# Splitting the second layer's input-projection weights into high and low parts ahead of time, through a DRAM scratch tile, and fetching them ready-made in the planned mixer

A Trainium2 kernel in Tile, reviewed for correctness before it was run.

## The reference

~~~python
import math
import jax, jax.numpy as jnp
from jax import lax
import numpy as np
D_MODEL = 1024
BATCH = 1
SEQ = 512
DEPTH = 2
N_META = 16
Q_BLOCK = 128
GROUP_HEAD_DIM = 64
D_MIX = D_MODEL
ATTN_HEADS = 8
ATTN_HEAD_DIM = 64
D_ATTN = ATTN_HEADS * ATTN_HEAD_DIM
D_CONV = D_MIX // 4
D_SC = D_MIX - D_ATTN - D_CONV
CONV_KERNEL = 31
SC_KERNEL = 3
D_FF = 2816
FFN_KERNEL = 3
RMS_EPS = 1e-6
LN_EPS = 1e-5
IN_SPLITS = (D_ATTN, D_ATTN, D_ATTN, ATTN_HEADS,
             D_CONV, D_CONV,
             D_SC, D_SC, D_SC)
D_IN = sum(IN_SPLITS)
NEG_INF = -1e30
kernel_name = "hymba_style_fox_conformer_shortconv_hybrid"
def rms_norm(x, g):
    xf = x.astype(jnp.float32)
    y = xf * lax.rsqrt(jnp.mean(xf * xf, axis=-1, keepdims=True) + RMS_EPS)
    return (y * g.astype(jnp.float32)).astype(x.dtype)
def head_rms_norm(y, g):
    b, l, d = y.shape
    yf = y.astype(jnp.float32).reshape(b, l, d // GROUP_HEAD_DIM, GROUP_HEAD_DIM)
    yf = yf * lax.rsqrt(jnp.mean(yf * yf, axis=-1, keepdims=True) + RMS_EPS)
    return (yf.reshape(b, l, d) * g.astype(jnp.float32)).astype(y.dtype)
def layer_norm(x, g, b):
    xf = x.astype(jnp.float32)
    mu = jnp.mean(xf, axis=-1, keepdims=True)
    var = jnp.mean(jnp.square(xf - mu), axis=-1, keepdims=True)
    y = (xf - mu) * lax.rsqrt(var + LN_EPS)
    return (y * g.astype(jnp.float32) + b.astype(jnp.float32)).astype(x.dtype)
def causal_depthwise_conv(x, w):
    k, c = w.shape
    return lax.conv_general_dilated(
        x, w[:, None, :].astype(x.dtype), window_strides=(1,),
        padding=[(k - 1, 0)], dimension_numbers=("NWC", "WIO", "NWC"),
        feature_group_count=c)
def forgetting_attention(q, k, v, log_f):
    L = q.shape[1]
    scale = ATTN_HEAD_DIM ** -0.5
    F = jnp.cumsum(log_f, axis=1).transpose(0, 2, 1)
    def attend(start, end):
        qb = q[:, start:end]
        s = jnp.einsum("bqhd,bkhd->bhqk", qb, k[:, :end],
                       preferred_element_type=jnp.float32) * scale
        s = s + F[:, :, start:end, None] - F[:, :, None, :end]
        mask = jnp.arange(start, end)[:, None] >= jnp.arange(end)[None, :]
        s = jnp.where(mask, s, NEG_INF)
        p = jax.nn.softmax(s, axis=-1)
        return jnp.einsum("bhqk,bkhd->bqhd", p.astype(v.dtype), v[:, :end])
    outs = [attend(0, N_META)]
    for i in range((L - N_META) // Q_BLOCK):
        start = N_META + i * Q_BLOCK
        outs.append(attend(start, start + Q_BLOCK))
    return jnp.concatenate(outs, axis=1)
def mixer_sublayer(h, pre_g, post_g, w_in, b_forget, a_dw_w, a_dw_b, a_ln_g,
                   a_ln_b, a_pw_w, sc_conv_w, head_g, w_out):
    bsz, L, _ = h.shape
    u = rms_norm(h, pre_g)
    z = jnp.einsum("bld,de->ble", u, w_in)
    idx = np.cumsum(IN_SPLITS)[:-1].tolist()
    q, k, v, f_logit, a_val, a_gate, sc_b, sc_c, sc_x = jnp.split(z, idx, axis=-1)
    log_f = jax.nn.log_sigmoid((f_logit + b_forget).astype(jnp.float32))
    hs = (bsz, L, ATTN_HEADS, ATTN_HEAD_DIM)
    y_attn = forgetting_attention(q.reshape(hs), k.reshape(hs), v.reshape(hs), log_f)
    y_attn = y_attn.reshape(bsz, L, D_ATTN)
    a = a_val * jax.nn.sigmoid(a_gate)
    a = causal_depthwise_conv(a, a_dw_w) + a_dw_b
    a = jax.nn.silu(layer_norm(a, a_ln_g, a_ln_b))
    y_conv = jnp.einsum("blc,ce->ble", a, a_pw_w)
    y_sc = sc_b * causal_depthwise_conv(sc_c * sc_x, sc_conv_w)
    y = jnp.concatenate([y_attn, y_conv, y_sc], axis=-1)
    y = jnp.einsum("ble,ed->bld", head_rms_norm(y, head_g), w_out)
    return h + rms_norm(y, post_g)
def ffn_sublayer(h, pre_g, post_g, w_up, conv_w, w_down):
    u = rms_norm(h, pre_g)
    z = jnp.einsum("bld,df->blf", u, w_up)
    z = causal_depthwise_conv(z, conv_w)
    g, up = jnp.split(z, 2, axis=-1)
    y = jnp.einsum("blf,fd->bld", jax.nn.silu(g) * up, w_down)
    return h + rms_norm(y, post_g)
def setup_inputs(seed: int = 0) -> dict:
    key = jax.random.key(seed)
    ks = jax.random.split(key, 20)
    f32 = jnp.float32
    def nrm(k, shape, scale):
        return jax.random.normal(k, shape, f32) * scale
    def gain(k, shape):
        return 1.0 + 0.05 * jax.random.normal(k, shape, f32)
    x = jax.random.normal(ks[0], (BATCH, SEQ, D_MODEL), f32)
    meta_tokens = nrm(ks[1], (N_META, D_MODEL), 1.0)
    col_scale = np.ones((D_IN,), np.float32)
    f0 = 3 * D_ATTN
    col_scale[f0:f0 + ATTN_HEADS] = 0.1
    w_in = nrm(ks[2], (DEPTH, D_MODEL, D_IN), D_MODEL ** -0.5) * jnp.asarray(col_scale)
    b_forget = jax.random.uniform(ks[3], (DEPTH, ATTN_HEADS), f32, 3.0, 6.0)
    return {
        "x": x,
        "meta_tokens": meta_tokens,
        "mix_pre_g": gain(ks[4], (DEPTH, D_MODEL)),
        "mix_post_g": gain(ks[5], (DEPTH, D_MODEL)),
        "w_in": w_in,
        "b_forget": b_forget,
        "a_dw_w": nrm(ks[6], (DEPTH, CONV_KERNEL, D_CONV), CONV_KERNEL ** -0.5),
        "a_dw_b": nrm(ks[7], (DEPTH, D_CONV), 0.02),
        "a_ln_g": gain(ks[8], (DEPTH, D_CONV)),
        "a_ln_b": nrm(ks[9], (DEPTH, D_CONV), 0.02),
        "a_pw_w": nrm(ks[10], (DEPTH, D_CONV, D_CONV), D_CONV ** -0.5),
        "sc_conv_w": nrm(ks[11], (DEPTH, SC_KERNEL, D_SC), SC_KERNEL ** -0.5),
        "head_g": gain(ks[12], (DEPTH, D_MIX)),
        "w_out": nrm(ks[13], (DEPTH, D_MIX, D_MODEL), D_MIX ** -0.5),
        "ffn_pre_g": gain(ks[14], (DEPTH, D_MODEL)),
        "ffn_post_g": gain(ks[15], (DEPTH, D_MODEL)),
        "ffn_w_up": nrm(ks[16], (DEPTH, D_MODEL, 2 * D_FF), D_MODEL ** -0.5),
        "ffn_conv_w": nrm(ks[17], (DEPTH, FFN_KERNEL, 2 * D_FF), FFN_KERNEL ** -0.5),
        "ffn_w_down": nrm(ks[18], (DEPTH, D_FF, D_MODEL), D_FF ** -0.5),
    }
def reference(x, meta_tokens, mix_pre_g, mix_post_g, w_in, b_forget, a_dw_w,
              a_dw_b, a_ln_g, a_ln_b, a_pw_w, sc_conv_w, head_g, w_out,
              ffn_pre_g, ffn_post_g, ffn_w_up, ffn_conv_w, ffn_w_down):
    bsz = x.shape[0]
    meta = jnp.broadcast_to(meta_tokens[None].astype(x.dtype), (bsz, N_META, x.shape[-1]))
    h = jnp.concatenate([meta, x], axis=1)
    for l in range(DEPTH):
        h = mixer_sublayer(h, mix_pre_g[l], mix_post_g[l], w_in[l], b_forget[l],
                           a_dw_w[l], a_dw_b[l], a_ln_g[l], a_ln_b[l], a_pw_w[l],
                           sc_conv_w[l], head_g[l], w_out[l])
        h = ffn_sublayer(h, ffn_pre_g[l], ffn_post_g[l], ffn_w_up[l],
                         ffn_conv_w[l], ffn_w_down[l])
    return h[:, N_META:]
_drawn_inputs = setup_inputs
def setup_inputs(seed=0):
    import zlib
    import numpy as np
    out = dict(_drawn_inputs(seed))
    spreads = {}
    factors = {'a_ln_b': 4.381}
    for name, (base, spread) in spreads.items():
        noise = np.random.default_rng([zlib.crc32(name.encode()), seed]).standard_normal(out[name].shape)
        drawn = base * np.exp(spread * noise) if base else spread * noise
        out[name] = __import__('jax').numpy.asarray(drawn.astype(out[name].dtype))
    for name, factor in factors.items():
        out[name] = (out[name] * factor).astype(out[name].dtype)
    return out
~~~

## The kernel before

This version passed the check below.

Parts that the change does not touch are left out, as marked.

~~~python
from collections import deque
from contextlib import ExitStack
import concourse.bass as bass
import concourse.tile as tile
from concourse import mybir
from concourse._compat import with_exitstack
from concourse.masks import make_identity, make_upper_triangular
F32 = mybir.dt.float32
F32R = mybir.dt.float32r
BF16 = mybir.dt.bfloat16
AF = mybir.ActivationFunctionType
ALU = mybir.AluOpType
P = 128
D = 1024
KD = D // P
L = 528
N_META = 16
H = L // 2
DEPTH = 2
HEADS = 8
DH = 64
CK = 31
DFF = 2816
NF = DFF // P
PARTS = (8, 7, 7)
AHEAD = 2
CHUNK = 1056
WCHUNK = 1024
WIDE = 5
SPLIT = {"w_out": 4, "ffn_w_down": 6}
FIRST = {"w_out": 4, "ffn_w_down": 6}
RMS_EPS = 1e-6
LN_EPS = 1e-5
NEG = -1e30
APART = 2
NRS, NCS, APS = 1, 4, 0
GA = True
WP = 0
YE = YF = 9; YM = 4
WE = 0.5
NPT = 3
LATE = 6
WARM, WARM_US = 20, 5.6
_COLS = {}
# ... lines 45 to 50 left out
NPV = _n
NGAIN = _COLS["a_ln_b"]
C_Q, C_K, C_V, C_F, C_AV, C_AG, C_SB, C_SC, C_SX = 0, 512, 1024, 1536, 1544, 1800, 2056, 2312, 2568
def chunk_list():
    out = []
    for l in range(DEPTH):
        def win(*spans, k0=0, kn=KD):
            out.append(("w_in", l, k0, kn, spans))
# ... lines 59 to 61 left out
        for kind, j in mixer_steps():
# ... lines 63 to 70 left out
            elif kind in SC_COL:
                win((SC_COL[kind] + P * j, P))
            elif kind == "pw":
                out.append(("a_pw_w", l, 0, 2, [(0, 256)]))
        for m in range(KD):
            out.append(("w_out", l, 0, KD, [(P * m, P)]))
# ... lines 77 to 84 left out
    return out
def chunk_cols(c):
    return sum(n for _, n in c[4])
def wide_ids(chunks):
    out = set(range(1, FIRST["ffn_w_down"]))
    for i, c in enumerate(chunks):
        if c[0] == "w_out" or (c[0] == "ffn_w_down" and c[2] + c[3] == NF):
            m = c[4][0][0] // P
            if m > KD - SPLIT[c[0]]:
# ... lines 94 to 97 left out
SC_COL = {"sc_c": C_SC, "sc_x": C_SX, "sc_b": C_SB}
def mixer_steps():
    return [("sc_c", 0), ("sc_x", 0), ("v", 0), ("q", 0), ("k", 0), ("sc_b", 0), ("q", 1), ("k", 1), ("q", 2),
            ("k", 2), ("v", 1), ("q", 3), ("k", 3), ("sc_c", 1), ("pw", 0), ("sc_x", 1), ("sc_b", 1)]
class Tok:
    def __init__(self, time=None):
# ... lines 104 to 117 left out
class Ring:
    def __init__(self, bufs, taken=()):
        bufs = range(bufs) if isinstance(bufs, int) else bufs
        self.slots = deque(Slot() for _ in range(len(bufs) - len(taken)))
        for i, t in zip(bufs, self.slots):
            t.buf = i
            t.close()
        self.slots.extend(taken)
    def take(self, slot):
        slot.buf = self.slots.popleft().buf
        self.slots.append(slot)
class When:
# ... lines 130 to 135 left out
class Soonest:
# ... lines 137 to 139 left out
    def time(self):
        return min((t for w in self.waits if (t := w.time) is not None), default=None)
class Head:
    def __init__(self, ring):
        self.ring = ring
    @property
    def time(self):
        return self.ring.slots[0].time
class Flow:
    HOP = 0.06
    def __init__(self):
# ... lines 151 to 157 left out
        self.n = 0
    def op(self, eng, us, fn, after=(), prio=1, lat=0.0, takes=()):
        tok = Tok()
        self.n += 1
        waits = list(after) + [Head(r) for r, _ in takes]
        self.pend.setdefault(eng, []).append((prio, self.n, us, fn, waits, tok, lat, self.now, takes))
        self.free.setdefault(eng, 0.0)
        return tok
# ... lines 166 to 168 left out
    def thread(self, gen, first=False):
        self.threads.insert(0 if first else len(self.threads), [gen, [Tok(self.pe)]])
    def grab(self, ring, slot=None):
        while True:
            t = ring.slots[0].time
            if t is not None and t <= self.pe:
                slot = slot or Slot()
                ring.take(slot)
                return slot
            yield [Head(ring)]
    @staticmethod
    def ready(waits, least=0.0):
# ... lines 181 to 187 left out
    def settled(self):
        return all(t[0] in self.lasting for t in self.threads) and all(o[0] >= 2 for ops in self.pend.values() for o in ops)
    def run(self, stop=None):
        while True:
            if stop is not None and stop():
                return
            best = None
            for eng, ops in self.pend.items():
                can = [(r + self.HOP, o) for o in ops if (r := self.ready(o[4], o[7])) is not None]
                if can:
                    start = max(self.free[eng], min(r for r, _ in can))
                    o = min((o[0], r, o[1], o) for r, o in can if r <= start)[3]
                    if o[0] >= self.yields:
                        soon = [(r, q[0], q[1], q) for r, q in can if q[0] < o[0] - 0.5 and r < start + 0.6 * o[2]]
                        if soon:
                            start, _, _, o = min(soon)
                    if best is None or start < best[0]:
                        best = (start, eng, o)
            can = [(r, i) for i, t in enumerate(self.threads) if (r := self.ready(t[1])) is not None]
            if can:
                start = max(self.pe, min(r for r, _ in can))
                if best is None or start < best[0]:
                    best = (start, None, self.threads[min(i for r, i in can if r <= start)])
            if best is None:
                assert not self.threads and not any(self.pend.values()), "nothing can go on"
                return
            start, eng, o = best
            self.now = start
            if eng is not None:
                self.pend[eng].remove(o)
                _, _, us, fn, _, tok, lat, _, takes = o
                for r, slot in takes:
                    r.take(slot)
                fn()
                self.free[eng] = start + us
                tok.time = start + us + lat
                continue
            self.pe = max(self.pe, start)
# ... lines 226 to 244 left out
def tile_hybrid_trunk(ctx: ExitStack, tc: tile.TileContext, xT, wflat, pv_d, out):
    nc = tc.nc
    PSUM = bass.MemoryType.PSUM
    uid = [0]
    def T(pool, shape, dt, tag, bufs=None):
        uid[0] += 1
        kw = {} if bufs is None else {"bufs": bufs}
        return pool.tile(list(shape), dt, tag=tag, name=f"{tag}_{uid[0]}", **kw)
    const = ctx.enter_context(tc.tile_pool(name="const", bufs=1))
    keep = ctx.enter_context(tc.tile_pool(name="keep", bufs=1))
    wp = ctx.enter_context(tc.tile_pool(name="wp", bufs=3))
    PE, ACT = mybir.EngineType.PE, mybir.EngineType.Activation
    DVE, POOL = mybir.EngineType.DVE, mybir.EngineType.Pool
    psum = T(ctx.enter_context(tc.tile_pool(name="psum", bufs=1, space=PSUM)), [P, 8, 512], F32, "psum")
    pring = [None]
    PAIRS = (0, 5)
# ... lines 261 to 268 left out
    pvs = []
    for l in range(DEPTH):
        pv = T(const, [P, NPV], F32, f"pv{l}")
        (nc.gpsimd if l else nc.sync).dma_start(pv, pv_d[l])
        pg = T(const, [P, NGAIN], F32, f"pg{l}")
        nc.vector.tensor_scalar_mul(pg, pv[:, :NGAIN], -0.5)
# ... lines 275 to 302 left out
    EXPSET = "natural_log_exp_and_others"
    nc.scalar.preload_act_table_set(EXPSET)
    flow = Flow()
    uhi = T(keep, [P, KD, L], F32R, "uhi")
    ulo = T(keep, [P, KD, L], F32R, "ulo")
    rz0 = T(keep, [P, H], F32, "rz0")
    def half_sl(hf):
        return slice(H * hf, H * (hf + 1))
    def load_h(pool, src, prio=0):
        t = T(pool, [P, KD, L], F32, "h", 1)
        at = {(hf, k0): flow.op("sp", dma_us(2 * H), lambda k0=k0, hf=hf: nc.sync.dma_start(
            t[:, k0:k0 + 2, half_sl(hf)], src[:, k0:k0 + 2, half_sl(hf)]), prio=prio + 3 * hf, lat=dma_lat(2 * H))
            for hf in range(2) for k0 in range(0, KD, 2)}
        return t, at
    dram = ctx.enter_context(tc.tile_pool(name="dram", bufs=1, space=bass.MemoryType.DRAM))
    h_dram = T(dram, [P, KD, L], F32, "h_dram")
    g_dram = [T(dram, [2, HEADS, L], F32, f"g_dram{l}") for l in range(DEPTH)]
    chunks = chunk_list()
    offs = []
    o = 0
    for c in chunks:
        offs.append(o)
        o += P * c[3] * chunk_cols(c)
    ready = deque()
    wpos = [0]
    wide = wide_ids(chunks)
    wx = [None]
    pw_place = [None]
    def wtile(i, tag):
        if chunks[i][0] == "a_pw_w":
            if tag == "whi":
                pw_place[0] = pw_place[0]()
            n = chunks[i][3] * chunk_cols(chunks[i])
            return pw_place[0][:, :n] if tag == "whi" else pw_place[0][:, n:2 * n]
        return T(wx[0], [P, WCHUNK], F32R, tag) if i in wide else T(wp, [P, CHUNK], F32R, tag)
    def prep_one():
        i = wpos[0]
        if i >= len(chunks):
            return
        wpos[0] += 1
        kn, n = chunks[i][3], chunk_cols(chunks[i])
        sz = kn * n
        raw = T(wp, [P, CHUNK], F32, "raw", 3)
        nc.sync.dma_start(raw[:, :sz], wflat[offs[i]:offs[i] + P * sz].rearrange("(p s) -> p s", p=P))
        hi, lo = wtile(i, "whi"), wtile(i, "wlo")
        nc.scalar.copy(hi[:, :sz], raw[:, :sz])
        nc.vector.tensor_sub(lo[:, :sz], raw[:, :sz], hi[:, :sz].bitcast(F32))
        ready.append((i, tuple(t[:, :sz].rearrange("p (k n) -> p k n", n=n) for t in (hi, lo))))
    def prefetch(n):
        while wpos[0] < len(chunks):
            if wpos[0] not in wide and sum(i not in wide for i, _ in ready) >= n:
                return
            prep_one()
    def next_w():
        prefetch(1 + AHEAD)
        return ready.popleft()[1]
    def act(us, fn, *after, **kw):
        return flow.op("act", us, fn, after, **kw)
    def dve(us, fn, *after, **kw):
        return flow.op("dve", us, fn, after, **kw)
    def gp(us, fn, *after, **kw):
        return flow.op("pool", us, fn, after, **kw)
    def dma(out, in_, *after, **kw):
        return flow.op("sp", 0.35, lambda: nc.sync.dma_start(out, in_), after, **kw)
    class Early:
        def __init__(self, spans, y, y_at):
            self.spans, self.y, self.y_at = spans, y, y_at
            self.ws, self.t, self.tok = [], {}, {}
            self.slot = {hf: Slot() for hf in range(2)}
        def begin(self, hf, i, *after):
            if not self.ws:
                self.ws = blocks_w(2)
            self.slot[hf].buf = i
            flow.thread(self.steps(hf, i, after))
            flow.lasting.append(flow.threads[-1][0])
        def steps(self, hf, i, after):
            a, z = self.spans[hf]
            halves = (hf,) if a >= H * hf and z <= H * (hf + 1) else (0, 1)
            there = {k: When(lambda k=k: [t for h in halves for t in self.y_at[k, h]]
                             if all((k, h) in self.y_at for h in halves) else None) for k in range(KD)}
            yield list(after) + [b.tok for b in self.ws]
            self.t[hf] = mmt(i)
            n = 0
            while there:
                yield [Soonest(list(there.values()))]
                k = min((t, k) for k, w in there.items() if (t := w.time) is not None)[1]
                del there[k]
                for m in range(2):
                    mm3({hf: self.t[hf][:, m, :z - a]}, self.ws[m].w, [k], lambda b, k, hf: self.y[k][b][:, a:z],
                        start=n == 0, stop=n == KD - 1)
                    tok = flow.mm(3 * mm_us(z - a))
                    yield
                n += 1
            self.tok[hf] = [tok]
            if len(self.tok) == 2:
                for b in self.ws:
                    b.slot.close(tok, *self.tok[1 - hf])
    class Block:
        def __init__(self, w=None):
            self.w, self.tok, self.slot = w, Tok(0.0), Slot()
    raws = Ring(3)
    split = {"rot": Ring(3), "wide": Ring(WIDE), "pw": [Ring(1) for _ in range(DEPTH)]}
    coming = deque()
    def plan_begins():
        flow.now = flow.pe = max([flow.now, flow.pe] + list(flow.free.values()))
        p_rings()
        while ready:
            i, w = ready.popleft()
            coming.append((i, Block(w)))
        for kind, n in (("rot", 3), ("wide", WIDE)):
            split[kind] = Ring(n, [b.slot for i, b in coming if (i in wide) == (kind == "wide")])
    def plan_ends():
        flow.run()
        while coming:
            i, b = coming.popleft()
            ready.append((i, b.w))
    def plan_w(limit, prio=2):
        for i in range(wpos[0], min(limit, len(chunks))):
            plan_block(i, prio)
        wpos[0] = max(wpos[0], min(limit, len(chunks)))
    def plan_block(i, prio):
        kn, n = chunks[i][3], chunk_cols(chunks[i])
        sz = kn * n
        b = Block()
        box = {}
        slot = Slot()
        def load():
            box["raw"] = T(wp, [P, CHUNK], F32, "raw", 3)
            nc.sync.dma_start(box["raw"][:, :sz], wflat[offs[i]:offs[i] + P * sz].rearrange("(p s) -> p s", p=P))
        def high():
            box["hi"] = wtile(i, "whi")
            nc.scalar.copy(box["hi"][:, :sz], box["raw"][:, :sz])
        def low():
            lo = wtile(i, "wlo")
            nc.vector.tensor_sub(lo[:, :sz], box["raw"][:, :sz], box["hi"][:, :sz].bitcast(F32))
            b.w = tuple(t[:, :sz].rearrange("p (k n) -> p k n", n=n) for t in (box["hi"], lo))
        got = flow.op("sp", dma_us(sz), load, prio=prio, lat=dma_lat(sz), takes=[(raws, slot)])
        ring = split["pw"][chunks[i][1]] if chunks[i][0] == "a_pw_w" else split["wide" if i in wide else "rot"]
        a = act(act_us(sz), high, got, prio=prio, takes=[(ring, b.slot)])
        b.tok = dve(dve_us(sz), low, a, prio=prio)
        slot.close(b.tok)
        coming.append((i, b))
    def blocks_w(n):
        return [coming.popleft()[1] for _ in range(n)]
    def flow_w():
        b = blocks_w(1)[0]
        yield [b.tok]
        return b
    def mm3(dst, w, ks, rhs, start=True, stop=True, cols=slice(None)):
        n = len(ks)
        for i, k in enumerate(ks):
            for p, (a, b) in enumerate(((0, 0), (0, 1), (1, 0))):
                for hf, d in dst.items():
                    nc.tensor.matmul(d, lhsT=w[a][:, k, cols],
                                     rhs=rhs(b, k, hf),
                                     start=start and i == 0 and p == 0,
                                     stop=stop and i == n - 1 and p == 2)
    def u_rhs(b, k, hf):
        t = (uhi, ulo)[b]
        return t[:, k, H * hf:H * (hf + 1)]
    def two(t):
        return t.rearrange("p (a b) -> p a b", a=2)
    class First:
        def __init__(self, rhs, n, at):
            self.rhs, self.n, self.at = rhs, n, at
            self.ws, self.ps, self.tok = [], {}, {}
            self.slot = {(hf, i): Slot() for hf in range(2) for i in range(max(FIRST.values()))}
        def alone(self, hf, both, *ids):
            slots = [(yield from flow.grab(pring[0]["mm" if both else "s"], self.slot[hf, ids[0]]))]
            t = mmt(slots[0].buf) if both else psum[:, slots[0].buf]
            for j, i in enumerate(ids):
                self.ps[hf, i] = t[:, j, :self.n[hf]] if both else t[:, :self.n[hf]]
                yield [self.ws[i].tok]
                for k in range(KD):
                    yield [When(lambda: self.at.get((hf, k)))]
                    mm3({hf: self.ps[hf, i]}, self.ws[i].w, [k], self.rhs, start=k == 0, stop=k == KD - 1)
                    self.tok[hf, i] = flow.mm(3 * mm_us(self.n[hf]))
                    yield
        def steps(self, hf, *group):
            items = [i for b in group for i in b[1:]]
            yield [self.ws[i].tok for i in items]
            for both, *ids in group:
                if both is None:
                    for i in ids:
# ... lines 487 to 490 left out
                t = mmt(slot.buf) if both else psum[:, slot.buf]
                for j, i in enumerate(ids):
                    self.ps[hf, i] = t[:, j, :self.n[hf]] if both else t[:, :self.n[hf]]
            for k in range(KD):
                yield [When(lambda: self.at.get((hf, k - k % 2)))]
                for i in items:
                    mm3({hf: self.ps[hf, i]}, self.ws[i].w, [k], self.rhs, start=k == 0, stop=k == KD - 1)
                    tok = flow.mm(3 * mm_us(self.n[hf]))
                    if k == KD - 1:
                        self.tok[hf, i] = tok
                        if hf:
                            self.ws[i].slot.close(tok)
                yield
    class Norms:
# ... lines 505 to 508 left out
        def factors(self, rs, **apart):
            self.apart, self.alone = apart, {}
            self.rs_tiles, self.rs = rs, Ring(len(rs))
            self.sums = {}
        def c_tile(self, n):
            return T(self.pool, [P, 2, H], F32, "c", self.nc)[:, :, :n]
        def square(self, key, k, src, n, *after, prio=1):
# ... lines 516 to 522 left out
            if k == 0:
                a = act(us, lambda: squares(lambda: T(self.pool, [P, 2, H], F32, "acc", 2)[:, :, :n]), *after,
                        prio=prio, takes=[(self.acc, slot)])
                s["acc"], s["at"] = box, a
            else:
                a = act(us, lambda: squares(lambda: self.c_tile(n)), *after, prio=prio, takes=[(self.c, slot)])
                if k < KD - 2 * apart:
                    s["at"] = dve(dve_us(2 * n), lambda: nc.vector.tensor_add(s["acc"]["c"], s["acc"]["c"], box["c"]),
# ... lines 531 to 538 left out
        def square_alone(self, key, j, src, n, *after, prio=1):
            box, slot = {"tiles": (0,)}, Slot()
            def squares():
                box["c"] = self.c_tile(n)
                nc.scalar.activation(box["c"][:, 0, :], src, AF.Square)
            box["at"] = [act(act_us(n), squares, *after, prio=prio, takes=[(self.c, slot)])]
            self.sums[key]["parts"][j] = box, slot
            return box["at"][0]
        def factor(self, key, n, out=None):
            n_parts = 1 + (2 * self.alone[key] if key in self.alone else self.apart.get(key[0], 0))
            def there(j):
                part = self.sums.get(key, {"parts": {}})["parts"].get(j)
                return part[0]["at"] if part and (j or "there" in part[0]) else None
            p_slot = None
            for j in range(n_parts):
# ... lines 554 to 560 left out
                for i in tiles:
                    nc.tensor.matmul(ps, lhsT=om_d, rhs=box["c"][:, i, :], start=j + i == 0,
                                     stop=j + 1 == n_parts and i == tiles[-1])
                tok = flow.mm(len(tiles) * 0.0017 * n)
                slot.close(tok)
            s["free"] = mine = Slot()
            us, vs = act_us(n), dve_us(n)
            def ln():
                t = two(self.rs_tiles[mine.buf])
                s["t"], s["r"] = t[:, 0, :n], t[:, 1, :n]
                nc.scalar.activation(s["t"], ps, AF.Ln, bias=c_eps[RMS_EPS])
            a = act(us, ln, tok, prio=-1, takes=[(self.rs, mine)])
            b = act(us, lambda: nc.scalar.activation(s["t"], s["t"], AF.Exp, scale=-0.5), a, prio=-1)
            c = act(us, lambda: nc.scalar.activation(s["r"], s["t"], AF.Square), b, prio=-1)
# ... lines 575 to 581 left out
            s["r_at"] = dve(vs, last, d, prio=-1)
            if out is not None:
                mine.close(s["r_at"])
    def gained(h, y, a, z, k, g, after, prio):
        return [act(act_us(z - a) + 0.06, lambda i=i: nc.scalar.activation(
            y[:, k + i, a:z], h[:, k + i, a:z], AF.Copy, scale=g[:, k + i:k + i + 1]), after, prio=prio) for i in range(2)]
    def pre_norm(norms, key, hg, hg_at, a, z, at, hf, prio):
# ... lines 589 to 591 left out
        def pair(k, prio):
            y = hg[:, k:k + 2, a:z]
            hi = uhi[:, k:k + 2, a:z]
            f = dve(dve_us(2 * n), lambda: nc.vector.tensor_mul(y, y, s["r"].unsqueeze(1).to_broadcast([P, 2, n])),
                    s["r_at"], *hg_at[hf, k], prio=prio)
            c = act(act_us(2 * n), lambda: nc.scalar.copy(hi, y), f, prio=prio)
            d = dve(dve_us(2 * n), lambda: nc.vector.tensor_sub(ulo[:, k:k + 2, a:z], y, hi.bitcast(F32)), c, prio=prio)
            at[hf, k] = [c, d]
            return f
        s["free"].close(*[pair(k, prio + 0.01 * k) for k in range(0, KD, 2)])
    def post_norm(norms, key, nkey, h, h_at, a, z, yp, g, g_next, at, hf, prio, out_at, y_out, on_pe=()):
# ... lines 603 to 619 left out
        def pair(k, prio):
# ... lines 621 to 633 left out
            f = dve(dve_us(2 * n), lambda: nc.vector.tensor_add(hk, hk, y), e, *h_at, prio=prio)
            if g_next is not None:
                at[hf, k] = []
                for i in range(2):
                    hi, lo, gc = uhi[:, k + i, a:z], ulo[:, k + i, a:z], g_next[:, k + i:k + i + 1]
                    c = act(act_us(n) + 0.06, lambda i=i, hi=hi, gc=gc: nc.scalar.activation(
                        hi, hk[:, i, :], AF.Copy, scale=gc), f, prio=prio)
                    at[hf, k] += [c, dve(stt_us(n), lambda i=i, hi=hi, lo=lo, gc=gc: nc.vector.scalar_tensor_tensor(
                        lo, in0=hk[:, i, :], scalar=gc, in1=hi.bitcast(F32), op0=ALU.mult, op1=ALU.subtract), c, prio=prio)]
            if nkey is not None:
                norms.square(nkey, k, hk, n, f, prio=prio)
            out_at[hf, k] = f
# ... lines 646 to 648 left out
        for k in on_pe:
            yield [scaled[k // 2]]
            t, slots = sums[k]
            for i in range(2):
                nc.tensor.matmul(t[:, i], lhsT=ident, rhs=yp[:, k + i, a:z], start=False, stop=True)
            out_at[hf, k] = act(act_us(2 * n), lambda k=k, t=t: nc.scalar.copy(h[:, k:k + 2, a:z], t),
                                flow.mm(2 * 0.0017 * n), prio=prio)
            for slot in slots:
                slot.close(out_at[hf, k])
    QB = [(0, N_META)] + [(N_META + P * i, P) for i in range(4)]
    P0 = [0, L, 2 * L - P, 3 * L - 3 * P, 4 * L - 6 * P, 5 * L - 10 * P]
    class Front:
# ... lines 661 to 669 left out
        def gated(self, hf, j, tok, rz=None, rz_at=None):
            first, us = self.first, act_us(H)
            sig = self.sigs[j][:, half_sl(hf)]
            gate, got = first.ps[hf, 2 * j], first.ps[hf, 2 * j + 1]
            a = b = tok
            if rz is not None:
                a = b = dve(dve_us(H), lambda: nc.vector.tensor_mul(sig, gate, rz), tok, rz_at, prio=0)
            src = gate if rz is None else sig
# ... lines 678 to 680 left out
            b = act(us, lambda: nc.scalar.activation(sig, sig, AF.Exp, scale=-1.0), b)
            if rz is not None:
                b = dve(dve_us(H), lambda: nc.vector.tensor_mul(sig, sig, rz), b, prio=0)
            self.at[hf, j] = d = dve(dve_us(H), lambda: nc.vector.tensor_mul(
                self.apads[j][:, CK - 1 + H * hf:CK - 1 + H * (hf + 1)], got, sig), b, prio=0)
            for i in range(2):
                first.slot[hf, 2 * j + i].close(a, d)
    def mixer(l, ypool, first, close_first, spans, front, rz0_at):
# ... lines 689 to 691 left out
        def gcol(name, j):
            return pg[:, _COLS[name] + j:_COLS[name] + j + 1]
        begun_front = front is not None
        if not begun_front:
            front = Front(ms.enter_context(tc.tile_pool(name=f"mq{l}", bufs=1, reuse_waits="tile")), first)
        mq = front.pool
        mp = ms.enter_context(tc.tile_pool(name=f"mp{l}", bufs=1, reuse_waits="tile"))
# ... lines 699 to 711 left out
        def conv_taps():
            last = [gated_at[1, j] for j in range(2)]
            for i in range(CK):
                for j in range(2):
                    last[j] = dve(stt_us(L), lambda j=j, i=i: tap(j, i), last[j], prio=4 if i < CK - LATE else 0.5)
            taps.extend(last)
        def renorm(k):
            c = half_sl(0)
            hi, lo = uhi[:, k:k + 2, c], ulo[:, k:k + 2, c]
            box, slot = {}, Slot()
            def whole():
                box["t"] = two(T(mp, [P, L], F32, "yta", 2))
                nc.vector.tensor_add(box["t"], hi.bitcast(F32), lo.bitcast(F32))
            reads = [first.tok[0, i] for i in range(FIRST["ffn_w_down"])]
            d = dve(dve_us(2 * H), whole, *reads, prio=1, takes=[(un, slot)])
            d = dve(dve_us(2 * H), lambda: nc.vector.tensor_mul(
                box["t"], box["t"], rz0.unsqueeze(1).to_broadcast([P, 2, H])), d, rz0_at[0], prio=1)
            a = act(act_us(2 * H), lambda: nc.scalar.copy(hi, box["t"]), d, prio=1)
            d = dve(dve_us(2 * H), lambda: nc.vector.tensor_sub(lo, box["t"], hi.bitcast(F32)), a, prio=1)
            slot.close(d)
            renormed.append(d)
        un, renormed = Ring(2), []
        def firsts():
# ... lines 735 to 741 left out
            yield from first.steps(1, (True, 4, 5))
        if not begun_front:
            for j in range(2):
                gated(0, j, first.tok[0, 2 * j + 1], rz0, rz0_at[0])
            for k in range(0, KD, 2):
                renorm(k)
        flow.thread(firsts())
        flow.run(lambda: not flow.threads)
        sc, sc_at = {}, {}
        def sc_c(j):
            t = sc[j] = T(mq, [P, L], F32, "sccx")
            def use(hf, ps, tok, rz=None):
                c = half_sl(hf)
                if rz is not None:
                    e = dve(dve_us(H), lambda: nc.vector.tensor_mul(t[:, c], ps, rz), tok, prio=0)
                    sc_at[j, "c", hf] = dve(dve_us(H), lambda: nc.vector.tensor_mul(t[:, c], t[:, c], rz), e, prio=0)
                    return [e]
                sc_at[j, "c", hf] = act(act_us(H), lambda: nc.scalar.copy(t[:, c], ps), tok)
                return [sc_at[j, "c", hf]]
            return use
        def sc_x(j):
            t = sc[j]
            cx = T(mq, [P, L + 2], F32, "cxp")
            nc.gpsimd.memset(cx[:, :2], 0.0)
            got = []
            def shift(i):
                if i == 2:
# ... lines 769 to 772 left out
            def use(hf, ps, tok, rz=None):
                c = half_sl(hf)
                got.append(dve(dve_us(H), lambda: nc.vector.tensor_mul(cx[:, 2 + H * hf:2 + H * (hf + 1)], ps, t[:, c]),
                               tok, sc_at[j, "c", hf], prio=0))
                if hf:
                    d = got
                    for i in (2, 0, 1):
                        d = [dve(stt_us(L), lambda i=i: shift(i), *d, prio=3)]
                    sc_at[j, "x"] = d[0]
                return [got[-1]]
            return use
        def sc_b(j):
# ... lines 785 to 794 left out
        for i, make in ((4, sc_c), (5, sc_x)):
            use = make(0)
            for hf in range(2):
                evacs += use(hf, first.ps[hf, i], first.tok[hf, 5], rz0 if hf == 0 else None)
        flow.run(lambda: all(t.time is not None for t in evacs + renormed + list(gated_at.values())))
        close_first()
        ap = ms.enter_context(tc.tile_pool(name=f"ap{l}", bufs=1, side="right", reuse_waits="tile"))
# ... lines 802 to 823 left out
        def rsq(x, slot, eps, tok, prio=1):
# ... lines 825 to 827 left out
            def ln():
                box["r"], box["t"] = (T(mp, [P, H], F32, f"rs_{i}", 2) for i in "rt")
                nc.scalar.activation(box["r"], x, AF.Ln, bias=c_eps[eps] if eps else 0.0)
            a = act(us, ln, tok, prio=prio, takes=[(rings["rs"], mine)])
            b = act(us, lambda: nc.scalar.activation(box["r"], box["r"], AF.Exp, scale=-0.5), a, prio=prio)
            c = act(us, lambda: nc.scalar.activation(box["t"], box["r"], AF.Square), b, prio=prio)
# ... lines 834 to 839 left out
        def head_norm(i, yt, hf, x, slot, eps, tok):
# ... lines 841 to 847 left out
            mine.close(f)
            g = act(act_us(H), lambda: nc.scalar.copy(yhi[:, c], yt[:, c]), f)
            d = dve(dve_us(H), lambda: nc.vector.tensor_sub(ylo[:, c], yt[:, c], yhi[:, c].bitcast(F32)), g)
            y_at[i, hf] = [g, d]
# ... lines 852 to 871 left out
        nc.gpsimd.memset(vals[:, 4], 0.0)
        pw_place[0] = lambda: T(ap, [P, 1024], F32R, "pw")
        gt = T(ap, [P, 5, HEADS], F32, "gt")
        causal = T(ap, [P, 400], BF16, "causal")
# ... lines 876 to 896 left out
        def v_proj(j):
# ... lines 898 to 903 left out
            def out(b, n, ps, tok):
                src = ps[:n, :256].rearrange("p (h d) -> p h d", d=DH)
                c = _COLS["b_forget"]
                a = act(act_us(256), lambda: nc.scalar.copy(vals[:n, b, 4 * j:4 * j + 4], src), tok)
                vs.append(a)
                if nw == 256:
# ... lines 910 to 913 left out
            for b in range(5):
                n = min(P, L - P * b)
                ps, slot = yield from bank("mm")
                for k in range(KD):
                    w = wv[k // 4]
                    for p, (wi, ui) in enumerate(((0, 0), (0, 1), (1, 0))):
                        nc.tensor.matmul(ps[:n, :nw],
                                         lhsT=(uhi, ulo)[ui][:, k, P * b:P * b + n],
                                         rhs=w[wi][:, k % 4, :],
                                         start=k == 0 and p == 0, stop=k == KD - 1 and p == 2)
                    tok = flow.mm(3 * mm_us(nw))
                    if k < KD - 1:
# ... lines 926 to 934 left out
        def forget_gate(toks):
# ... lines 936 to 955 left out
            for b0, b1 in ((0, 3), (3, 5)):
# ... lines 957 to 962 left out
                w = z - P * b0
                a = act(act_us(w), lambda ps=ps, c=c, w=w: nc.scalar.copy(g_hl[0][:, c], ps[:HEADS, :w]),
                        flow.mm(0.3 * (b1 - b0)), prio=0)
                los.append(dve(dve_us(w), lambda ps=ps, c=c, w=w: nc.vector.tensor_sub(
# ... lines 967 to 969 left out
            for hd in range(4):
                gate_rows(hd, *los)
            g_done.extend(dma(g_dram[l][p], g_hl[p].bitcast(F32), *los, lat=2.0) for p in range(2))
            gate_at["all"] = True
        gate_at, g_done = {}, []
        def gate_rows(hd, *after):
            aux = rows(hd)[1].start
            gate_at[hd] = []
            for p in range(2):
                src = g_hl[p][hd:hd + 1].bitcast(F32) if hd < 4 else g_dram[l][p, hd:hd + 1]
                gate_at[hd].append(dma(kh[hd % 4][0][aux + p:aux + p + 1, :].bitcast(F32), src, *after, lat=2.0))
        q_at, q2_at, k_at, k2_at, st_at, max_at = {}, {}, {}, {}, {}, {}
        def q_proj(j):
            free = [When(lambda hd=hd: st_at.get(hd)) for hd in (2 * j - 4, 2 * j - 3)] if j > 1 else [zero]
            yield free
            zeros = {hd: gp(0.55, lambda hd=hd: nc.gpsimd.memset(qh[hd % 4][0][rows(hd)[2]].bitcast(F32), 0.0))
                     for hd in (2 * j, 2 * j + 1)} if j > 1 else {}
            def high(hd, c, ps):
                main = rows(hd)[0]
                nc.scalar.activation(qh[hd % 4][0][main, c], ps[main], AF.Copy, scale=DH ** -0.5)
# ... lines 990 to 994 left out
            def use(hf, ps, tok):
                out = []
                for hd in (2 * j, 2 * j + 1):
                    c = half_sl(hf)
                    a = act(act_us(H), lambda hd=hd: high(hd, c, ps), tok, prio=0)
                    d = dve(dve_us(H), lambda hd=hd: low(hd, c, ps), a, prio=0)
                    q_at.setdefault(hd, [zeros[hd]] if hd in zeros else []).append(a)
# ... lines 1002 to 1005 left out
            for hd in (2 * j, 2 * j + 1):
                main = rows(hd)[0]
                q1, q2 = qh[hd % 4]
                q2_at[hd].append(dma(q2[main].bitcast(F32), q1[main].bitcast(F32), *q_at[hd], lat=2.2))
        def k_proj(j):
            def high(hd, c, ps):
                main = rows(hd)[0]
                nc.scalar.copy(kh[hd % 4][0][main, c], ps[main])
            def low(hd, c, ps):
                main = rows(hd)[0]
                k1, k2 = kh[hd % 4]
                nc.vector.tensor_sub(k2[main, c], ps[main], k1[main, c].bitcast(F32))
            def use(hf, ps, tok):
                out = []
                for hd in (2 * j, 2 * j + 1):
                    c = half_sl(hf)
                    a = act(act_us(H), lambda hd=hd: high(hd, c, ps), tok, prio=0)
                    d = dve(dve_us(H), lambda hd=hd: low(hd, c, ps), a, prio=0)
                    q2_at[hd] += [a, d]
# ... lines 1025 to 1123 left out
        def weighing():
            flat = slice(N_META, L)
            for pr in range(HEADS // 2):
# ... lines 1127 to 1161 left out
                g = act(act_us(2 * N_META), lambda: nc.scalar.activation(zq, z[:, :2 * N_META], AF.Square), tok, prio=0)
                h0 = act(act_us(N_META), lambda: nc.scalar.copy(yt[:, :N_META], z[:, :N_META]), tok, *waits)
                h1 = act(act_us(w), lambda: nc.scalar.copy(yt[:, flat], x[:, :w]), tok, *waits)
                d0 = dve(0.19, lambda: nc.vector.tensor_add(sq[:, :N_META], zq[:, :N_META], zq[:, N_META:]), g, *waits, prio=0)
                d1 = dve(dve_us(w), lambda: nc.vector.tensor_add(sq[:, flat], sq[:, flat], s2[:, flat]), a, c, prio=0)
# ... lines 1167 to 1408 left out
    def wide_pool(name, pairs=()):
# ... lines 1410 to 1412 left out
        wx[0] = st.enter_context(tc.tile_pool(name=name, bufs=WIDE, side="right", reuse_waits="tile"))
# ... lines 1414 to 1420 left out
    ypool = ctx.enter_context(tc.tile_pool(name="yg", bufs=1))
# ... lines 1422 to 1424 left out
    front = Front(ms.enter_context(tc.tile_pool(name="mq0", bufs=1, reuse_waits="tile")), first)
    with tc.tile_pool(name="pre", bufs=2, reuse_waits="tile") as sp, tc.manual_schedule(engines=every):
# ... lines 1427 to 1484 left out
    for l in range(DEPTH):
# ... lines 1486 to 1501 left out
        with tc.tile_pool(name=f"fp{l}", bufs=2, reuse_waits="tile") as fp:
# ... lines 1503 to 1611 left out
def kernel(**inputs):
# ... lines 1613 to 1641 left out
    args = [nc.dram_tensor(k, v.shape, mybir.dt.from_np(v.dtype), kind="ExternalInput").ap()
            for k, v in arrays.items()]
    args.append(nc.dram_tensor("out_0_dram", (P, KD, L - N_META), F32, kind="ExternalOutput").ap())
# ... lines 1645 to 1650 left out
~~~

## The change

Layer 1's mixer spends ScalarE and VectorE time splitting its `w_in` chunks into float32r high and low parts. The change does that split earlier: on two of every five `next_w` calls it loads one piece, splits it in the wide weight pool and stores both parts to a DRAM tile, `split_w`. When layer 1's `w_in` blocks are planned, `plan_block` issues two DMAs straight into the weight tiles instead of a load, a copy and a subtract. The `fetched` and `filled` tokens keep DMA-filled and engine-filled blocks in ring order.

~~~diff
--- before.py
+++ after.py
@@ -347,15 +347,37 @@
         hi, lo = wtile(i, "whi"), wtile(i, "wlo")
         nc.scalar.copy(hi[:, :sz], raw[:, :sz])
         nc.vector.tensor_sub(lo[:, :sz], raw[:, :sz], hi[:, :sz].bitcast(F32))
         ready.append((i, tuple(t[:, :sz].rearrange("p (k n) -> p k n", n=n) for t in (hi, lo))))
+    ahead = [i for i, c in enumerate(chunks) if c[1] == DEPTH - 1 and c[0] == "w_in"]
+    split_w = T(dram, [len(ahead), 2, P, CHUNK], F32, "split_w")
+    home = {i: split_w[n] for n, i in enumerate(ahead)}
+    due, calls = deque(), [0]
+    for i in ahead:
+        sz = chunks[i][3] * chunk_cols(chunks[i])
+        due.extend([(i, 0, sz)] if sz <= WCHUNK else [(i, 0, sz // 2), (i, sz // 2, sz)])
+    def split_ahead():
+        if not due:
+            return
+        i, a, z = due.popleft()
+        sz = chunks[i][3] * chunk_cols(chunks[i])
+        raw = T(wp, [P, CHUNK], F32, "raw", 3)[:, :z - a]
+        nc.sync.dma_start(raw, wflat[offs[i]:offs[i] + P * sz].rearrange("(p s) -> p s", p=P)[:, a:z])
+        hi, lo = (T(wx[0], [P, WCHUNK], F32R, tag)[:, :z - a] for tag in ("whi", "wlo"))
+        nc.scalar.copy(hi, raw)
+        nc.vector.tensor_sub(lo, raw, hi.bitcast(F32))
+        for e, t in enumerate((hi, lo)):
+            nc.sync.dma_start(home[i][e][:, a:z], t.bitcast(F32))
     def prefetch(n):
         while wpos[0] < len(chunks):
             if wpos[0] not in wide and sum(i not in wide for i, _ in ready) >= n:
                 return
             prep_one()
     def next_w():
         prefetch(1 + AHEAD)
+        calls[0] += 1
+        if calls[0] % 5 in (0, 3):
+            split_ahead()
         return ready.popleft()[1]
     def act(us, fn, *after, **kw):
         return flow.op("act", us, fn, after, **kw)
     def dve(us, fn, *after, **kw):
@@ -402,8 +424,9 @@
             self.w, self.tok, self.slot = w, Tok(0.0), Slot()
     raws = Ring(3)
     split = {"rot": Ring(3), "wide": Ring(WIDE), "pw": [Ring(1) for _ in range(DEPTH)]}
     coming = deque()
+    fetched, filled = [], []
     def plan_begins():
         flow.now = flow.pe = max([flow.now, flow.pe] + list(flow.free.values()))
         p_rings()
         while ready:
@@ -435,11 +458,22 @@
         def low():
             lo = wtile(i, "wlo")
             nc.vector.tensor_sub(lo[:, :sz], box["raw"][:, :sz], box["hi"][:, :sz].bitcast(F32))
             b.w = tuple(t[:, :sz].rearrange("p (k n) -> p k n", n=n) for t in (box["hi"], lo))
+        ring = split["pw"][chunks[i][1]] if chunks[i][0] == "a_pw_w" else split["wide" if i in wide else "rot"]
+        if i in home:
+            def fetch():
+                ws = wtile(i, "whi"), wtile(i, "wlo")
+                for t, d in zip(ws, (home[i][0], home[i][1])):
+                    nc.sync.dma_start(t[:, :sz].bitcast(F32), d[:, :sz])
+                b.w = tuple(t[:, :sz].rearrange("p (k n) -> p k n", n=n) for t in ws)
+            b.tok = flow.op("sp", 2 * dma_us(sz), fetch, filled, prio=prio, lat=dma_lat(sz), takes=[(ring, b.slot)])
+            fetched[:] = [b.tok]
+            coming.append((i, b))
+            return
         got = flow.op("sp", dma_us(sz), load, prio=prio, lat=dma_lat(sz), takes=[(raws, slot)])
-        ring = split["pw"][chunks[i][1]] if chunks[i][0] == "a_pw_w" else split["wide" if i in wide else "rot"]
-        a = act(act_us(sz), high, got, prio=prio, takes=[(ring, b.slot)])
+        a = act(act_us(sz), high, got, *fetched, prio=prio, takes=[(ring, b.slot)])
+        filled[:] = [a]
         b.tok = dve(dve_us(sz), low, a, prio=prio)
         slot.close(b.tok)
         coming.append((i, b))
     def blocks_w(n):
~~~

## The check

The check is the build for the chip, then a run in the instruction-level simulator with its race detector on. The run must end, and the outputs must be finite and agree with the reference within bounds. The ways it can end:

A. it passes
B. a data race: two accesses to the same memory (SBUF, PSUM or DRAM) that nothing orders, a PSUM bank conflict among them
C. a semaphore race: a wait that different increments can meet, or an increment or clear that is not ordered with a wait and can change what the wait sees
D. deadlock or hang: instructions wait on each other for ever, whether the build finds the cycle, the simulator stops, or the run times out
E. NaN or inf turns up in an output or on the way
F. wrong values: finite, but they differ from the reference by more than the check allows
G. a read of memory that was never written or still holds another tile's data, or an access out of bounds
H. the build refuses the kernel: no space, an operand or instruction that the hardware rules do not allow, or a check of the builder such as low-precision accumulation
I. the chip stops the program with an error

## The review, before the run

**Does every piece reach DRAM before it is fetched?** This place deserves the least trust. `home` covers every layer-1 `w_in` chunk, written or not. Nothing flushes `due` or asserts that it is empty.
- D_IN is 2824 columns. The chunks are 4 for the gated convolution, 2 each for `sc_c`, `sc_x` and `sc_b`, 4 each for `q` and `k`, and 2 per `v` projection, so 22 in all.
- Two chunks are 4 × 264 = 1056 wide, above `WCHUNK`, so each becomes two pieces. `due` holds 24 entries.
- `calls[0] % 5 in (0, 3)` fires at 3, 5, 8, 10 and so on. The 24th firing is at call 60.
- Layer 0's feed-forward part has 44 up and 24 down chunks, 68 in all. Some go through `blocks_w`: the first four up chunks through `First`, and probably the split tail of the last down part.
- A count of 56 gives 22 firings and 58 gives 23. Only 60 or more gives 24.
- The loop that calls `next_w` is not shown. Two in five over sixty calls is exactly 24, which looks like a rate chosen from the real count. A shortfall would leave `sc_b` 1 (and perhaps `sc_x` 1) unwritten, and the simulator would supply NaN.

**Wide pool slots.** `split_ahead` borrows `whi` and `wlo` from `wx[0]`, five slots each. Each loan ends with its DRAM store, which is earlier in program order than the next loan. A cycle needs all five slots held by blocks whose matmuls come later. Last-part down blocks m = 3..7 are such blocks, and `prefetch` takes wide blocks eagerly. By the count above, m = 0 would be call 57 and does not fire; m = 1 would be call 58 and does. However, at m = 1 the old `prefetch` would itself ask for a sixth wide tile, and that version passed. So either that step is planned or the scheduler tolerates the wait. The pool must also be open throughout the feed-forward part, which the excerpt does not show.

**DRAM ordering.** `split_w` is a Tile DRAM tile, like `h_dram` and `g_dram`, so Tile tracks store-to-fetch dependencies. The Trainium skill's DMA page says that queue order alone does not protect a dependent read; here the tracked dependency supplies the completion wait.

**Ring order in the planner.** A fetch takes its ring slot on SP, while ordinary blocks take theirs on ACT.
- `flow.op("sp", ..., fetch, filled, ...)` waits for the previous `high`, and `high` waits for `*fetched`. `op` copies the list, so later edits of `filled` are harmless.
- Two fetches of one ring share an engine and a head, and the sequence number breaks ties.
- A fetch may be emitted before the preceding `low`, swapping two `wlo` tiles. Both ring slots were already granted, so their old readers precede both. No cycle follows.
- `pw` keeps the old path and its own ring. It waits on the `sc_c` 1 fetch, and the `sc_x` 1 fetch waits on `pw`. This is acyclic.

**Raw buffers.** Extra `raw` tiles use the same three slots. Each is released by the subtract that follows it. A fetch never takes a slot from `raws`.

**Shapes.** Halves are 528 wide and land at `[:, a:z]`; the fetch reads `[:, :1056]`. The flat `(k n)` layout is unchanged. The wide layer-1 blocks are 1024, which fits.

**Dtypes.** Both DMA directions view float32r as F32 through `bitcast`, so neither casts. By the Trainium skill's DMA page, a cast would require the GpSimd queue. `q2` and the gate rows already arrive by the same bitcast. The values are the same rounded parts, so numerics do not change.

**Space.** No new SBUF or PSUM is taken. DRAM scratch is 22 × 2 × 128 × 1056 × 4 bytes, about 24 MB.

The exact fit of 24 pieces to sixty calls, and the explicit ordering tokens, favour a working version. The hidden call count keeps the doubt open.

Chances: A 0.62, B 0.03, C 0.01, D 0.08, E 0.08, F 0.02, G 0.10, H 0.05, I 0.01.

Forecast: A

## The result

The version produced NaN or inf.

~~~text
NonfiniteError: split_w_22_114 has 131072 nan elements, 100%
~~~

## The repair

A later version passed the same check. Against the failing version:

~~~diff
--- before.py
+++ after.py
@@ -369,19 +369,19 @@
             nc.sync.dma_start(home[i][e][:, a:z], t.bitcast(F32))
     def prefetch(n):
         while wpos[0] < len(chunks):
             if wpos[0] not in wide and sum(i not in wide for i, _ in ready) >= n:
                 return
             prep_one()
     def next_w():
         prefetch(1 + AHEAD)
         calls[0] += 1
-        if calls[0] % 5 in (0, 3):
+        if calls[0] % 7 in (1, 3, 5):
             split_ahead()
         return ready.popleft()[1]
     def act(us, fn, *after, **kw):
         return flow.op("act", us, fn, after, **kw)
     def dve(us, fn, *after, **kw):
         return flow.op("dve", us, fn, after, **kw)
     def gp(us, fn, *after, **kw):
         return flow.op("pool", us, fn, after, **kw)
     def dma(out, in_, *after, **kw):
~~~

## Why

The fault is the pacing line in `next_w`, `if calls[0] % 5 in (0, 3):`, together with a fetch path that never checks the result. `home` maps every layer-1 `w_in` chunk to a place in `split_w`. `plan_block` fetches from it on `if i in home:`, whether or not `split_ahead` has stored that chunk. Nothing empties `due` before the fetches, asserts that it is empty, or falls back to the old load and split.

**What the message says.** 131072 is 128 × 1024: one part of a 1024-wide chunk over all partitions, as in `nc.sync.dma_start(t[:, :sz].bitcast(F32), d[:, :sz])`. All of it is NaN. The simulator fills memory that was never written with NaN, so no store had reached this place. A wholly unwritten chunk 1056 wide would have shown 135168 elements.

**Demand.** The 22 layer-1 `w_in` chunks, two of them 1056 wide and cut in halves, make 24 entries in `due`. These counts rest on the column layout and on how `v_proj` indexes its weights; part of `chunk_list` is left out.

**Supply.** Residues 3 and 0 modulo 5 fire at calls 3, 5, 8, 10 and so on. The 22nd firing is at call 55, the 23rd at 58 and the 24th at 60. `due` is drained in order with `popleft`, so a shortfall leaves the last pieces unwritten when they are fetched, and these are 1024 wide.

**Number of calls.** Layer 0's feed-forward part has 44 up chunks. `FIRST["w_out"]` is 4, which leaves 40 for `next_w`. Of its 24 down chunks, the last part has 8; if those eight go through the planner, 16 remain. That gives 56 calls and 22 firings, two short. The missing pieces would then be the last two in `mixer_steps`, `sc_x` 1 and `sc_b` 1.

**The repair.** Its only changed line is `if calls[0] % 7 in (1, 3, 5):`. Three firings in seven calls put the 24th at call 54, since 7 × 7 + 5 = 54. All 24 pieces are then stored before a layer with 56 calls ends.

This cures the fault for these sizes, because the store now precedes the fetch in code order. It does not silence a check. The coupling remains: a change in `PARTS`, `FIRST` or the chunk list can bring the shortfall back with nothing in the code to report it. An assertion that `due` is empty before the layer-1 fetches would stop the build on a shortfall, and giving `home` only the chunks already stored would leave the others on the old path (neither was run).

The `fetched` and `filled` tokens, the `bitcast` views and the borrowing of wide-pool slots are the same in the passing version and have nothing to do with the fault.

**What stays open.** The call sites of `next_w` are left out. If all the calls in question precede the tail fetches, the two runs bound their number: the failure needs fewer than 60, the pass at least 54. Neither the exact count nor the number of missing pieces is shown.

## On a chip

It would do harm on a chip too: the fetch would load whatever bytes the DRAM scratch held as layer-1 weights, and the output would be wrong unless those bytes happened to be the right ones, with nothing in the code to notice it. This rests on the code; nothing shown says what unwritten DRAM holds on a chip.

## The review in hindsight

The review found the right place and named the consequence: "A shortfall would leave `sc_b` 1 (and perhaps `sc_x` 1) unwritten, and the simulator would supply NaN." It nevertheless chose A and gave E only 0.08.

The step that went wrong is "Two in five over sixty calls is exactly 24, which looks like a rate chosen from the real count." It assumed sixty calls because the rate fits sixty, which takes the line under test as evidence for itself.

Its own figures pointed below sixty. It had 68 chunks, took off four through `First`, and expected the split tail of the last down part to go through `blocks_w`. It also placed m = 0 at call 57 and m = 1 at call 58. Call 60 would therefore be m = 3, which it had already listed among the wide tail blocks. Planning all eight blocks of the last part leaves 56 calls; planning only the five wide ones leaves 59. That gives 22 or 23 firings for 24 pieces.

The call sites are left out, so the total could not be proved. The subtraction from printed constants was still stronger evidence than the neatness of the rate, and it should have moved most of the weight to E.

## What to carry to other kernels

When background work is paced by a counter inside another loop, count the firings up to the first consumer and compare them with the number of work items, halves included. Derive the trip count from the loop's own constants, never from the pacing rate. Where a consumer takes its data from a table of all items, look for a line that guarantees each was produced: a drain, an assertion or a fallback. A NaN count that equals exactly one transfer, at 100%, points to a store that was not issued before that transfer.
